# A change to a kernel

A Trainium2 kernel in raw Bass. Each change is traced through the code before it is run; then its result is given, and at the end why.

## The inputs

From the reference program:

~~~python
D_MODEL = 1024
BATCH = 1
SEQ = 512
DEPTH = 1
ATTN_HEADS = 8
ATTN_HEAD_DIM = 64
ATTN_WIDTH = ATTN_HEADS * ATTN_HEAD_DIM
IDX_HEADS = 8
IDX_DIM = 64
TOPK_MAX = 256
Q_BLOCK = 128
REL_BUCKETS = 32
REL_MAX_DISTANCE = 128
RWKV_HEADS = 8
RWKV_HEAD_DIM = 64
RWKV_WIDTH = RWKV_HEADS * RWKV_HEAD_DIM
DECAY_LORA = 64
AAA_LORA = 64
GATE_LORA = 160
FFN_HIDDEN = ((8 * D_MODEL + 3 * 256 - 1) // (3 * 256)) * 256
RMS_EPS = 1e-6
GN_EPS = 64e-5
ATTN_SPLITS = (ATTN_WIDTH, ATTN_WIDTH, ATTN_WIDTH, IDX_HEADS * IDX_DIM, IDX_DIM, IDX_HEADS)
RWKV_SPLITS = (RWKV_WIDTH, RWKV_WIDTH, RWKV_WIDTH, DECAY_LORA, AAA_LORA, GATE_LORA)
ATTN_IN = sum(ATTN_SPLITS)
RWKV_IN = sum(RWKV_SPLITS)
GATE_IN = 2 * D_MODEL
IN_WIDTH = ATTN_IN + RWKV_IN + GATE_IN
_first_inputs = first_inputs
_narrow_inputs = first_inputs
CHUNK = 64
D_RNN = 1280
RNN_HEADS = 20
RNN_HEAD_DIM = D_RNN // RNN_HEADS
CONV_WIDTH = 4
LRU_C = 8.0
D_SGU = 1024
SGU_GROUPS = 8
SGU_BLOCK = 128
N_BRANCH = 2
def setup_inputs(seed=0):
    out = dict(first_inputs(seed))
    for name, value in second_inputs(seed + 1).items():
        if name != "x":
            out[name + "_2"] = value
    for name, value in third_inputs(seed + 2).items():
        if name != "x":
            out[name + "_3"] = value
    return out
def setup_inputs(seed=0):
    import zlib
    import numpy as np
    out = dict(_drawn_inputs(seed))
    spreads = {}
    factors = {'norm_mix_g_2': 2.677,
     'lru_lambda_2': 82.104,
     'a_log_3': 2.977,
     'g_norm_mlp_3': 2.869,
     'conv_w_2': 26.448,
     'conv_b_2': 55.36,
     'lru_w_a_2': 29.344,
     'lru_b_a_2': 64.0,
     'lru_w_x_2': 25.672,
     'lru_b_x_2': 64.0,
     'w_branch_a_2': 8.0}
    for name, (base, spread) in spreads.items():
        noise = np.random.default_rng([zlib.crc32(name.encode()), seed]).standard_normal(out[name].shape)
        drawn = base * np.exp(spread * noise) if base else spread * noise
        out[name] = __import__('jax').numpy.asarray(drawn.astype(out[name].dtype))
    for name, factor in factors.items():
        out[name] = (out[name] * factor).astype(out[name].dtype)
    return out
~~~

## The kernel

This version passes the check below. Parts that the changes do not touch are left out, as marked.

~~~python
from contextlib import ExitStack
import numpy as np
import concourse.bass as bass
from concourse import mybir
F32 = mybir.dt.float32
F32R = mybir.dt.float32r
ALU = mybir.AluOpType
ACT = mybir.ActivationFunctionType
P = 128
T = 512
NT = T // P
D = 1024
DC = D // P
HD = 64
RING = 4
SLAB = DC
LOOK = 2
# ... lines 18 to 30 left out
MERGE_SLABS = {"w_merge1": [8], "w_merge2": [6, 6, 6], "w_merge3": [6, 6]}
GATES = {1: 2, 2: 2, 3: 3}
EARLY_2, EARLY_M, EARLY_L = 7, 5, 8
STAGING = 3
NREL = T + P
BUCKETS = 32
VEC = {}
# ... lines 38 to 78 left out
    for base in (0, 32):
# ... lines 80 to 92 left out
    def up(self, sem):
        self.made[sem.name] = self.made.get(sem.name, 0) + 1
        return 1
    def own(self, sem):
        return self.made[sem.name]
    def next(self, sem, k=1):
        self.seen[sem.name] = self.seen.get(sem.name, 0) + k
        return self.seen[sem.name]
def program(nc, a, out):
    ctx = ExitStack()
    with ctx:
        def twice(name, shape):
            at = nc.sbuf_base
            plain = ctx.enter_context(nc.sbuf_tensor(name, shape, F32))
            return plain, nc.alloc_sbuf_tensor_at(f"{name}_r", shape, F32R, offset=at)
        xh_at = -(-nc.sbuf_base // 32) * 32
        xh = ctx.enter_context(nc.sbuf_tensor("xh", [P, DC, T], F32R))
        xh_plain = nc.alloc_sbuf_tensor_at("xh_plain", [P, DC, T], F32, offset=xh_at)
        x_raw, xl = twice("x_raw", [P, DC, T])
        slab, slab_low = twice("slab", [P, RING, SLAB * P])
        slab_high = ctx.enter_context(nc.sbuf_tensor("slab_high", [P, RING, SLAB * P], F32R))
        staging = ctx.enter_context(nc.sbuf_tensor("staging", [P, STAGING, T], F32))
        cst = ctx.enter_context(nc.sbuf_tensor("cst", [P, NCST], F32))
        vec = ctx.enter_context(nc.sbuf_tensor("vec", [P, NVEC], F32))
# ... lines 117 to 123 left out
        def S(name):
            if name not in sems:
                sems[name] = ctx.enter_context(nc.semaphore(name))
            return sems[name]
        psum_for = {"act": S("psum_for_act"), "dve": S("psum_for_dve"),
                    "act_beside": S("beside_for_act"), "dve_beside": S("beside_for_dve")}
        evac_by = {"act": S("evac_by_act"), "dve": S("evac_by_dve"),
                   "act_beside": S("beside_by_act"), "dve_beside": S("beside_by_dve")}
        landed = [S(f"slab_landed_{i}") for i in range(RING)]
        def W(i, n=1):
            if i >= NW:
                g, k = divmod(i - NW, DC)
                return (x_raw if g else xh_plain)[:, k:k + n, :].rearrange("p c t -> p (c t)")
            return work[:, i * T:(i + n) * T]
        def W3(i, n):
            return W(i, n).rearrange("p (c t) -> p c t", c=n)
        def WR(i, n=1):
            g, k = divmod(i, GROUP)
            assert k + n <= GROUP
            return work_r[g][:, k * T:(k + n) * T]
        def plain(ap):
            return ap.bitcast(F32)
# ... lines 146 to 162 left out
        def feed_forward(up, n_up, down, parts):
            ups = [(up, n_up * sum(parts[:p]), n_up * k, DC) for p, k in enumerate(parts)]
            downs = [(f"{down}_{p}", 0, DC, k) for p, k in enumerate(parts)]
            return [ups[0]] + [x for p in range(1, len(parts)) for x in (ups[p], downs[p - 1])] + [downs[-1]]
        AHEAD_M, AHEAD_L, IN_GDN, FIRST_D = 16, 16, (16, 16), 12
        stream = [("w_in_a", 0, 32, DC), ("w_gates1", 0, 16, DC), ("w_merge1", 0, 8, 0), ("w_out1", 0, DC, DC)]
# ... lines 169 to 180 left out
        merge_slabs = MERGE_SLABS
        def ffn_stages(name, parts):
            order = [("up", 0)] + [x for p in range(1, len(parts)) for x in (("up", p), ("down", p - 1))]
            order += [("down", len(parts) - 1)]
            return [(f"{kind}{name}_{p}", p, kind == "up") for kind, p in order]
        def hidden_at(p):
# ... lines 187 to 192 stand in the diff
                if t < n + nb * DC:
                    j, g = divmod(t - n, nb)
                    return a[f"gates_{block_no}"][j, :, g * T:(g + 1) * T]
                n += nb * DC
# ... lines 197 to 207 left out
        AFTER_ATTENTION = 16
# ... lines 209 to 222 left out
        def _(pe):
            n = Count()
            handed = {"act": 0, "dve": 0, "act_beside": 0, "dve_beside": 0}
            last = [None] * 8
            slabs = [0]
            begun = S("slab_begun")
            def hand(b, who):
                handed[who] += 1
                last[b] = (evac_by[who], handed[who])
                return 1
            def mark(stage):
                handed_at[stage] = dict(handed)
            def product(b, weights, moving, start, stop):
                wh, wl = weights
                mh, ml = moving
                first = pe.matmul(bank[b][:, :], wh, mh, start=start, stop=False)
                pe.matmul(bank[b][:, :], wh, ml, start=False, stop=False)
                end = pe.matmul(bank[b][:, :], wl, mh, start=False, stop=stop)
                return first, end
            def dense(stage, n_slabs, kc, moving, whos, ready):
# ... lines 243 to 247 left out
                def some(i, count, first):
                    for j in range(count):
                        slot = (base + j) % RING
                        pe.wait_ge(S("slab_split"), i * RING + (base + j + 1))
# ... lines 252 to 254 left out
                        else:
                            pe.wait_ge(evac_by[who_of[j]], hand0[who_of[j]] + rank[j] + 1 +
                                       each[who_of[j]] * (i - 1))
                        for k in range(kc):
# ... lines 259 to 261 left out
                            one, ins = product(j, (slab_high[:, slot, at], slab_low[:, slot, at]), moving(k),
                                               k == 0, k == kc - 1)
                            if k == 0:
                                one.then_inc(begun, 1)
# ... lines 266 to 278 left out
            early = [0]
            early_blocks = [None]
            def early_gates(products):
                for _ in range(products):
                    t, k = divmod(early[0], DC)
                    b = t % 4
                    if k == 0:
                        slot = slabs[0] % RING
                        slabs[0] += 1
                        pe.wait_ge(S("slab_split"), slabs[0])
# ... lines 289 to 292 left out
                    one, ins = product(b, (slab_high[:, slot, at], slab_low[:, slot, at]), (xh[:, k, :], xl[:, k, :]),
                                       k == 0, k == DC - 1)
                    if k == 0:
                        one.then_inc(begun, 1)
# ... lines 297 to 299 left out
                    early[0] += 1
            def merge(name, nb, high, low, n_tiles):
                layout = merge_slabs[name]
                mark(name)
                for j in range(DC):
                    at, left, c = -1, 0, 0
                    for g, width in enumerate(n_tiles):
                        b = branch_bank(nb, j, g)
                        if last[b]:
                            pe.wait_ge(*last[b])
                        for k in range(width):
                            fresh = left == 0
                            if fresh:
                                at += 1
                                left, pos = layout[at], 0
                                slot = slabs[0] % RING
                                slabs[0] += 1
                                pe.wait_ge(S("slab_split"), slabs[0])
                            if j == 0:
                                pe.wait_ge(S("branch_split"), n.next(S("branch_split")))
                            col = slice(pos * P, (pos + 1) * P)
                            one, ins = product(b, (slab_high[:, slot, col], slab_low[:, slot, col]),
                                               (WR(high + c), WR(low + c)), k == 0, k == width - 1)
                            pos, left, c = pos + 1, left - 1, c + 1
# ... lines 324 to 329 stand in the diff
                for k, t in enumerate(tiles):
                    if ready is not None:
                        pe.wait_ge(ready, n.next(ready))
                    ins = pe.matmul(bank[b][:, :], lhsT, t, start=(k == 0), stop=(k == len(tiles) - 1))
                ins.then_inc(psum_for[who], hand(b, who))
                return last[b]
            def turn(parts, b, who, row=0):
# ... lines 337 to 341 left out
                ins.then_inc(psum_for[who], hand(b, who))
# ... lines 343 to 345 left out
            def entry(stage):
                high, low = entries[stage][2:4]
                mark(f"{stage}_entry")
                for j in range(RING):
                    slot = slabs[0] % RING
                    slabs[0] += 1
                    pe.wait_ge(S("slab_split"), slabs[0])
                    if last[j]:
                        pe.wait_ge(*last[j])
                    for k in range(DC):
# ... lines 356 to 360 left out
                        one, ins = product(j, (slab_high[:, slot, at], slab_low[:, slot, at]),
                                           (WR(high[k]), WR(low[k])), k == 0, k == DC - 1)
                        if k == 0:
                            one.then_inc(begun, 1)
                    ins.then_inc(psum_for["dve"], hand(j, "dve"))
# ... lines 366 to 374 left out
            def turn_start(x, first):
                pe.wait_ge(S("inverse_start"), n.next(S("inverse_start")))
                waits = []
                for hf in range(2):
                    if last[first + hf]:
                        pe.wait_ge(*last[first + hf])
# ... lines 381 to 385 left out
                    ins.then_inc(psum_for["act"], hand(first + hf, "act"))
                    waits.append([last[first + hf]])
                return waits
            def merge_levels(x, tt, am, off, waits, beside):
# ... lines 390 to 394 left out
                for lv in range(1, 7):
# ... lines 396 to 398 left out
                    for hf in halves:
# ... lines 400 to 414 left out
                        ins.then_inc(psum_for["act"], hand(4 + hf, "act"))
# ... lines 416 to 418 left out
                    for hf in halves:
                        pe.wait_ge(*products[hf])
                        if lv == 6:
# ... lines 422 to 425 left out
                            ins.then_inc(psum_for["dve"], hand(4 + hf, "dve"))
                            waits[hf].append(last[4 + hf])
                            continue
                        for b, lhs, rhs in ((6 + hf, xT, tt), (4 + hf, tt, xT)):
# ... lines 430 to 435 left out
                            ins.then_inc(psum_for["dve"], hand(b, "dve"))
# ... lines 437 to 451 left out
            for b, (at, w) in ((6, (0, T)), (7, (T, P))):
                if last[b]:
                    pe.wait_ge(*last[b])
                pe.matmul(bank[b][0:8, 0:w], W(61)[0:BUCKETS, 0:8], work[0:BUCKETS, 59 * T + at:59 * T + at + w],
                    start=True, stop=True)\
                    .then_inc(psum_for["act"], hand(b, "act"))
# ... lines 458 to 460 left out
            for h in range(8):
                if last[6 + h % 2]:
                    pe.wait_ge(*last[6 + h % 2])
                pe.matmul(bank[6 + h % 2][:, :], C("flip"), W(40 + h), start=True, stop=True)\
                    .then_inc(psum_for["act"], hand(6 + h % 2, "act"))
# ... lines 466 to 494 left out
            def values(g):
# ... lines 496 to 503 left out
                ins.then_inc(psum_for["act"], hand(7, "act"))
# ... lines 505 to 514 left out
            def low_rank(c):
# ... lines 516 to 519 left out
                pe.matmul(bank[4][:, :], wa[0:HD, s], W(28)[0:HD, :], start=True, stop=True)\
                    .then_inc(psum_for["act"], hand(4, "act"))
                if last[5]:
                    pe.wait_ge(*last[5])
                pe.matmul(bank[5][:, :], wa[HD:P, s], W(28)[HD:P, :], start=True, stop=True)\
                    .then_inc(psum_for["act"], hand(5, "act"))
# ... lines 526 to 528 left out
                pe.matmul(bank[6][:, :], g1[0:32, s], W(31)[0:32, :], start=False, stop=True)\
                    .then_inc(psum_for["act"], hand(6, "act"))
# ... lines 531 to 546 left out
            def masked_products(ch, heads):
                cs = slice(ch * P, (ch + 1) * P)
                for h in heads:
# ... lines 550 to 554 left out
                    pe.matmul(bank[b][:, 2 * P:4 * P], W(12 + h // 2)[r, cs], rhs, start=True, stop=True)\
                        .then_inc(psum_for["dve_beside"], hand(b, "dve_beside"))
# ... lines 557 to 562 left out
            def right_side(ch):
# ... lines 564 to 574 left out
                for c, par in pairs:
# ... lines 576 to 578 left out
                    if c == 3:
                        ins.then_inc(psum_for["dve_beside"], hand(par, "dve_beside"))
            def inverse_times(ch):
# ... lines 582 to 590 left out
                ins.then_inc(psum_for["act_beside"], hand(2, "act_beside"))
            def outputs(ch):
# ... lines 593 to 600 left out
                for c, par in pairs:
                    ins = pe.matmul(at(c, par), W(30)[:, cols(c, par)],
                                    W(PRODUCTS[ch % 2] + 2 * c + par)[:, 3 * P:4 * P], start=False, stop=(c == 3))
                    if c == 3:
                        ins.then_inc(psum_for["act_beside"], hand(par, "act_beside"))
            def state(ch):
# ... lines 607 to 613 left out
                ins.then_inc(psum_for["dve_beside"], hand(3, "dve_beside"))
# ... lines 615 to 633 left out
            mark("groupnorm")
            for c in range(4):
                if last[4 + c % 2]:
                    pe.wait_ge(*last[4 + c % 2])
                pe.matmul(bank[4 + c % 2][:, :], pair, W(58 + c), start=True, stop=True)\
                    .then_inc(psum_for["dve"], hand(4 + c % 2, "dve"))
# ... lines 640 to 646 stand in the diff
                    h, l = hidden_at(p)
                    if up:
                        if p == 0:
# ... lines 650 to 652 left out
                    else:
                        dense(stage, DC, parts[p], lambda k: (WR(h + k), WR(l + k)), ["dve"], S("hidden_split"))
# ... lines 655 to 659 left out
            mark("lru")
            for c in range(RC):
                for w, b in ((51, 4), (56, 5)):
                    if last[b]:
                        pe.wait_ge(*last[b])
                    pe.matmul(bank[b][:, :], W(w, 5)[:, c * P:(c + 1) * P], W(21 + c), start=True, stop=True)\
                        .then_inc(psum_for["act"], hand(b, "act"))
            early_gates(EARLY_2 * DC)
            dense("uv", 16, DC, xnk, ["act"], None)
            mark("sgu")
            pe.wait_ge(evac_by["act"], handed["act"])
# ... lines 671 to 679 left out
            for g in range(8):
# ... lines 681 to 686 left out
                ins.then_inc(psum_for["dve"], hand(b, "dve"))
# ... lines 688 to 699 left out
            for h in range(4):
# ... lines 701 to 703 left out
                pe.matmul(bank[5][:, :], sel[0:4, :], W(22)[0:4, :], start=True, stop=True)\
                    .then_inc(psum_for["dve"], hand(5, "dve"))
                for s in range(NT):
                    if last[6 + s % 2]:
                        pe.wait_ge(*last[6 + s % 2])
                    pe.matmul(bank[6 + s % 2][:, s * P:T], W(4 + h)[:, s * P:(s + 1) * P], W(h)[:, s * P:T],
                        start=True, stop=True)\
                        .then_inc(psum_for["dve"], hand(6 + s % 2, "dve"))
                if last[6]:
                    pe.wait_ge(*last[6])
                pe.matmul(bank[6][:, :], sel[0:4, :], W(24)[0:4, :], start=True, stop=True)\
                    .then_inc(psum_for["act"], hand(6, "act"))
                mark(f"floor{h}")
                pe.wait_ge(S("weights_ready"), n.next(S("weights_ready")))
                for lhs, b in ((ones, 5), (None, 4)):
# ... lines 719 to 723 left out
                    ins.then_inc(psum_for["dve"], hand(b, "dve"))
# ... lines 725 to 728 left out
                pe.matmul(bank[7][:, :], ones, W(44), start=True, stop=True).then_inc(psum_for["act"], hand(7, "act"))
            dense("in_l", 16, DC, xnk, ["act"], None)
            pe.wait_ge(S("gla_load"), n.next(S("gla_load"), 16))
            for c in range(4):
                if last[4 + c % 2]:
                    pe.wait_ge(*last[4 + c % 2])
                pe.matmul(bank[4 + c % 2][:, :], W(40)[64:80, c * P:(c + 1) * P], W(16)[64:80, :], start=True,
                    stop=True)\
                    .then_inc(psum_for["act"], hand(4 + c % 2, "act"))
# ... lines 738 to 741 left out
            def weighted_values(h):
# ... lines 743 to 749 left out
                ins.then_inc(psum_for["act"], hand(6, "act"))
            def squares_sum(h):
# ... lines 752 to 754 left out
                pe.matmul(bank[7][:, :], ones, W(42 + h % 2), start=True, stop=True)\
                    .then_inc(psum_for["act"], hand(7, "act"))
# ... lines 757 to 876 left out
        def _(sp):
# ... lines 878 to 882 left out
            begun = S("slab_begun")
            count = 0
            for name, row, slabs, blocks in stream:
                w = a[name]
                if name in merge_slabs:
                    col = 0
                    sizes = merge_slabs[name]
                    for j in range(DC):
                        col = 0
# ... lines 892 to 929 left out
        def _(act):
# ... lines 931 to 938 left out
            def steps_of(stage, n_slabs, body=None, peel=False):
# ... lines 940 to 947 left out
                first = 1 if peel else 0
# ... lines 949 to 959 left out
            early = [0, 0]
# ... lines 961 to 972 left out
            def send_gates(products, until=None):
                ready = early[1] // DC
                early[1] += products
                while early[0] < (ready if until is None else until):
                    send_gate()
# ... lines 978 to 993 left out
            def high_next():
                if to_split[0] < total_slabs:
                    high_part(to_split[0])
                to_split[0] += 1
            def x_tile(stage, c, sem, value):
                x0, _, high, low, sq = entries[stage]
# ... lines 1000 to 1100 left out
            def x_high(c):
                _, _, high, low, _ = entries["in_a"]
                act.wait_ge(S("raw_gained"), n.next(S("raw_gained")))
                act.copy(WR(high[c]), W(low[c])).then_inc(S("raw_high"), n.up(S("raw_high")))
            def x_square(c):
                x0, _, _, _, sq = entries["in_a"]
# ... lines 1107 to 1149 left out
            for h in range(8):
                act.wait_ge(psum_for["act"], n.next(psum_for["act"]))
                act.copy(W(40 + h), bank[6 + h % 2][:, :]).then_inc(S("evac_by_act"), n.up(S("evac_by_act")))
            act.wait_ge(S("qk_normed"), n.next(S("qk_normed"), 8))
            for t in range(NT):
                act.wait_ge(psum_for["act"], n.next(psum_for["act"]))
                act.copy(W(48 + t), bank[4 + t % 2][:, :]).then_inc(evac, n.up(evac))
# ... lines 1157 to 1175 left out
            def turned(g):
                i, h = steps[g]
                act.wait_ge(psum_for["act"], n.next(psum_for["act"]))
                act.copy(W(59 + g % 2)[:, 0:(i + 1) * P], bank[6][:, 0:(i + 1) * P]).then_inc(evac, n.up(evac))
                act.wait_ge(evac, n.own(evac))
            def valued(g):
# ... lines 1182 to 1184 left out
                act.copy(W(32 + h // 2)[r, i * P:(i + 1) * P], bank[7][r, 0:P]).then_inc(evac, n.up(evac))
# ... lines 1186 to 1209 left out
            def low_rank(c):
# ... lines 1211 to 1215 left out
                act.copy(W(36 + c), bank[6][:, :]).then_inc(evac, n.up(evac))
            for c in range(4):
                act.wait_ge(evac_by["dve"], handed_at["key_sums"]["dve"] + c + 1)
# ... lines 1219 to 1238 left out
            def pack_blocks(sources, packed, heads):
                for k, at in enumerate(sources):
                    o = W(packed).rearrange("p (h t) -> p h t", t=HD)[:, k * heads:(k + 1) * heads, :]
                    act.copy(o[0:HD], at[0:HD, :, 0:HD]).then_inc(S("blocks_packed"), n.up(S("blocks_packed")))
                    act.copy(o[HD:P], at[HD:P, :, HD:P]).then_inc(S("blocks_packed"), n.up(S("blocks_packed")))
            two = lambda hf: slice(hf * 256, (hf + 1) * 256)
            def start_copies(x, first):
                for hf in range(2):
                    act.wait_ge(psum_for["act"], n.next(psum_for["act"]))
                    act.copy(W(x)[:, two(hf)], bank[first + hf][:, 0:256]).then_inc(evac, n.up(evac))
            def level_copies(lv, tt):
                r = slice(HD if lv == 6 else 0, P)
                for hf in range(2):
                    act.wait_ge(psum_for["act"], n.next(psum_for["act"]))
                    act.copy(W(tt)[r, two(hf)], bank[4 + hf][r, 0:256]).then_inc(evac, n.up(evac))
            def whole_copies(xT, whole):
                for r in (slice(0, HD), slice(HD, P)):
                    act.copy(whole[r, :, r], W(xT).rearrange("p (h t) -> p h t", t=HD)[r])\
                        .then_inc(S("inverse_whole"), n.up(S("inverse_whole")))
            eight = lambda i: W(i, 2).rearrange("p (h t) -> p h t", h=8)
            for_beside, by_beside = psum_for["act_beside"], evac_by["act_beside"]
            yv = W(58, 4).rearrange("p (c t) -> p c t", c=4)
            def start_chunk(ch):
                act.wait_ge(evac_by["dve_beside"], handed_at[f"products{ch}"]["dve_beside"])
                pack_blocks([W3(PRODUCTS[ch % 2], 8)[:, :, 0:P]], PACKED[ch % 2], 8)
# ... lines 1264 to 1267 left out
            def outputs(ch):
                for par in range(2):
                    r = slice(HD * par, HD * par + HD)
# ... lines 1271 to 1276 stand in the diff
                    level_copies(lv, 52)
                    if ch and lv == 2:
# ... lines 1279 to 1284 stand in the diff
                if ch < NT - 1:
                    start_chunk(ch + 1)
                whole_copies(LEVEL_X[ch % 2] + 1, eight(WHOLE[ch % 2]))
# ... lines 1288 to 1293 stand in the diff
            for c in range(4):
                act.wait_ge(psum_for["act"], n.next(psum_for["act"]))
                act.activation(W(44 + c), bank[6 + c % 2][:, :], ACT.Ln, bias=eps[0.00064], scale=1.0 / HD)\
                    .then_inc(evac, n.up(evac))
# ... lines 1298 to 1314 stand in the diff
                        if j:
                            act.wait_ge(evac_by["dve"], handed_at[name]["dve"] + nb * j)
                        act.dma_start(W(sg + nb * ((j + 1) % 2), nb), a[f"gates_{block_no}"][j + 1])\
                            .then_inc(S(f"gates_back_{(j + 1) % 2}"), 16)
                    act.wait_ge(S(f"gates_back_{j % 2}"), n.next(S(f"gates_back_{j % 2}"), 16))
                    act.activation(W(sg + nb * (j % 2), nb), W(sg + nb * (j % 2), nb), ACT.Sigmoid)\
                        .then_inc(S("sigmoids_ready"), n.up(S("sigmoids_ready")))
                    if j:
                        act.wait_ge(S("merged_ready"), n.next(S("merged_ready")))
                        act.copy(xh[:, j - 1, :], W(merged + j - 1))\
                            .then_inc(S("merged_high"), n.up(S("merged_high")))
# ... lines 1326 to 1333 stand in the diff
                act.activation(W(11 + q), W(11 + q), ACT.Gelu_apprx_tanh).then_inc(S("g_early"), n.up(S("g_early")))
            b0 = tiles("in_b")
            G = W3(13, RC - 2)
            def gelu(i, b):
# ... lines 1338 to 1359 left out
            send_gates(0, 16 + 1)
            for c in range(RC):
                act.activation(W(31 + c), W(31 + c), ACT.Exp, scale=SM(30 + c)).then_inc(chain, n.up(chain))
                if c == RC // 2:
                    send_gates(0, 16 + 2)
            act.wait_ge(chain, n.own(chain))
            for c in range(RC):
                act.activation(W(51 + c), W(31 + c), ACT.Square).then_inc(S("a_square"), n.up(S("a_square")))
                if c == 2:
                    send_gates(0, 16 + 3)
            send_gates(0, 16 + 4)
# ... lines 1371 to 1373 left out
            send_gates(0, 16 + EARLY_2)
# ... lines 1375 to 1395 left out
            for t in range(NT):
                for hf in range(2):
                    act.wait_ge(psum_for["act"], n.next(psum_for["act"]))
                    act.copy(W(37 + 2 * t + hf), bank[6 + hf][:, :]).then_inc(evac, n.up(evac))
# ... lines 1400 to 1404 left out
            act.dma_start(a["x_kept_2"], W3(0, DC)).then_inc(S("x_stored"), 16)
            m0 = tiles("in_m")
            for t in range(18 - RING):
# ... lines 1408 to 1411 left out
                act.copy(W(12 + t if t < 6 else t - 6), bank[t % RING][:, :]).then_inc(evac, 1)
# ... lines 1413 to 1415 left out
            act.wait_ge(evac_by["dve"], handed_at["in_m_entry"]["dve"] + RING)
# ... lines 1417 to 1429 left out
            act.copy(SM(100, 16), bank[4][:, 0:16]).then_inc(evac, n.up(evac))
            act.wait_ge(evac, n.own(evac))
            for t in range(NT):
                act.wait_ge(psum_for["act"], n.next(psum_for["act"]))
                act.copy(W(25 + t), bank[4 + t % 2][:, :]).then_inc(evac, n.up(evac))
# ... lines 1435 to 1440 left out
            for h in range(4):
# ... lines 1442 to 1446 left out
                act.copy(W(41), bank[6][:, :]).then_inc(evac, n.up(evac))
# ... lines 1448 to 1602 left out
        def _(dve):
# ... lines 1604 to 1608 left out
            def x_tile(stage, c):
                x0, _, high, low, sq = entries[stage]
# ... lines 1611 to 1633 left out
            def norm(stage, evictions):
                x0, _, _, _, sq = entries[stage]
# ... lines 1636 to 1671 left out
            def low_parts(first, high, count, has_high, done):
                for c in range(count):
                    dve.wait_ge(has_high, n.next(has_high))
                    dve.tensor_tensor(WR(first + c), W(first + c), plain(WR(high + c)), ALU.subtract)\
                        .then_inc(done, n.up(done))
                dve.wait_ge(done, n.own(done))
# ... lines 1678 to 1704 left out
            def split_hidden(p, h0, i, per, b, first=0):
                h, l = hidden_at(p)
                high, low = [dyn(WR(t, 8).rearrange("p (c t) -> p c t", c=8), i * per + (first + b)) for t in (h, l)]
                raw = dyn(W3(l, 8), i * per + (first + b))
                dve.tensor_copy(high, raw).then_inc(S("hidden_high"), 1)
                dve.wait_ge(S("hidden_high"), i * per + (h0 + b + 1))
                dve.tensor_tensor(low, raw, plain(high), ALU.subtract).then_inc(S("hidden_split"), 1)
# ... lines 1712 to 1730 left out
            def squared_up(stage, p, k):
                first = 0
                if stage in entries:
                    squared_entry(stage)
                    first = RING
                    k -= RING
                a0, h0 = handed_at[stage]["act"], hidden[0]
                low = W3(hidden_at(p)[1], 8)
                s0 = n.made.get(S("hidden_square").name, 0)
                with dve.Fori(0, k // RING) as i:
                    for b in range(RING):
                        dve.wait_ge(evac_by["act"], i * RING + (a0 + b + 1))
                        dve.tensor_tensor(dyn(low, i * RING + (first + b)), W(56 + b), W(56 + b), ALU.mult)\
                            .then_inc(S("hidden_square"), 1)
                        dve.wait_ge(S("hidden_square"), i * RING + (s0 + b + 1))
                        split_hidden(p, h0, i, RING, b, first)
                n.made[S("hidden_square").name] = s0 + k
                hidden[0] += k
            def gated_up(stage, p, k):
                first = 0
                if stage in entries:
                    gated_entry(stage)
                    first = 2
                    k -= 2
                a0, h0, base = handed_at[stage]["act"], hidden[0], handed_at[stage]["dve"]
                low = W3(hidden_at(p)[1], 8)
                with dve.Fori(0, k // 2) as i:
                    for q in range(2):
                        dve.wait_ge(evac_by["act"], i * 2 + (a0 + q + 1))
                        dve.wait_ge(psum_for["dve"], i * 2 + (base + q + 1))
                        dve.tensor_tensor(dyn(low, i * 2 + (first + q)), W(56 + q), bank[2 * q + 1][:, :], ALU.mult)\
                            .then_inc(evac, 1)
                        dve.wait_ge(evac, i * 2 + (base + q + 1))
                        split_hidden(p, h0, i, 2, q, first)
# ... lines 1765 to 1768 left out
            def tail(name, parts, up_tiles, following):
                dve.wait_ge(S("x_back"), n.next(S("x_back"), 16))
# ... lines 1771 to 1777 left out
                        residual_entering(stage, following)
            def merge(name, nb, sg, out_at, tmp):
                def merged_low(j):
# ... lines 1781 to 1791 stand in the diff
                        dve.wait_ge(evac, n.own(evac))
                        if g:
                            sig = S("merged_ready") if g == nb - 1 else chain
                            dve.tensor_tensor(W(out_at + j), W(out_at + j), W(tmp), ALU.add).then_inc(sig, n.up(sig))
                            dve.wait_ge(sig, n.own(sig))
                    if j:
                        merged_low(j - 1)
                merged_low(DC - 1)
            def inverse_start(sources, xT, heads):
# ... lines 1801 to 1808 left out
                dve.tensor_tensor(o, C("block_ident").unsqueeze(1).broadcast_to([P, 8, HD]), o, ALU.subtract)\
# ... lines 1810 to 1812 left out
            def level_update(x):
                for hf in range(2):
                    for t, b in ((x, 6 + hf), (x + 1, 4 + hf)):
                        dve.wait_ge(psum_for["dve"], n.next(psum_for["dve"]))
                        dve.tensor_tensor(W(t)[:, two_of(hf)], W(t)[:, two_of(hf)], bank[b][:, 0:256], ALU.subtract)\
# ... lines 1818 to 1824 left out
            for col, val in ((300, 1e-6), (301, 64e-6), (302, 64e-5), (303, 1.0), (304, 15 * LN2)):
                dve.memset(SM(col), val).then_inc(chain, n.up(chain))
# ... lines 1827 to 1829 left out
            col = lambda name: vec[:, VEC[name][0]:VEC[name][0] + DC]
            dve.tensor_tensor(SM(270, DC), col("fin2"), col("mix3"), ALU.mult).then_inc(chain, n.up(chain))
            for p in range(DC // 2):
                x0, _, high, low, _ = entries["in_a"]
# ... lines 1834 to 1859 left out
            for i in range(1, NT):
                w = (i + 1) * P
                sc = work[:, mask_at[i]:mask_at[i] + w]
                for h in range(8):
                    k += 1
                    dve.wait_ge(evac_by["act"], handed_at["scores"]["act"] + k)
# ... lines 1866 to 1934 left out
            for c in range(4):
                dve.wait_ge(evac_by["act"], handed_at["rwkv"]["act"] + 3 * c + 2)
# ... lines 1937 to 1978 left out
            for_beside, by_beside = psum_for["dve_beside"], evac_by["dve_beside"]
# ... lines 1980 to 1985 left out
            def start_chunk(ch):
                dve.wait_ge(by_beside, n.own(by_beside))
                inverse_start([W3(PRODUCTS[ch % 2], 8)[:, :, 0:P]], LEVEL_X[ch % 2] + 1, 8)
# ... lines 1989 to 1994 left out
            def state(ch):
# ... lines 1996 to 2001 left out
                    dve.tensor_tensor(s3, s3, u3, ALU.add).then_inc(by_beside, n.up(by_beside))
                dve.wait_ge(by_beside, n.own(by_beside))
                dve.tensor_tensor(s3, s3, gg, ALU.mult).then_inc(S("state_ready"), n.up(S("state_ready")))
# ... lines 2005 to 2010 stand in the diff
                        level_update(LEVEL_X[ch % 2])
                    if ch and lv == 1:
                        right_side()
                    if ch and lv == 4:
# ... lines 2015 to 2020 stand in the diff
                coupling_block(eight(WHOLE[ch % 2]))
            right_side()
            for c in range(4):
# ... lines 2024 to 2027 left out
            for c in range(4):
                dve.wait_ge(S("y_rstd"), n.next(S("y_rstd")))
                dve.scalar_tensor_tensor(W(58 + c), W(58 + c), V("lnw", c), W(44 + c), ALU.mult, ALU.mult)\
                    .then_inc(chain, n.up(chain))
                dve.wait_ge(chain, n.own(chain))
# ... lines 2033 to 2042 stand in the diff
            dve.wait_ge(S("x_stored"), 16)
            xr = work[:, 0:RC * 515].rearrange("p (c t) -> p c t", c=RC)
            norm("in_b", scaled(lambda j: W(11 + j // 2) if j % 2 else xr[:, j // 2, 3:515]))
            dve.memset(xr[:, :, 0:3], 0.0).then_inc(chain, n.up(chain))
# ... lines 2047 to 2093 left out
            for c in range(RC):
                dve.wait_ge(evac_by["act"], handed_at["lru"]["act"] + 2 * c + 2)
# ... lines 2096 to 2161 left out
            dve.wait_ge(evac_by["act"], handed_at["c_turned"]["act"])
# ... lines 2163 to 2389 left out
        def _(pool):
# ... lines 2391 to 2394 left out
            def low_parts(n_slabs):
                s0 = done[0]
                n_slabs = min(n_slabs, total_slabs - s0)
                whole, rest = divmod(n_slabs, RING)
                def some(i, count):
                    for j in range(count):
                        slot = (s0 + j) % RING
                        pool.wait_ge(S("slab_high"), i * RING + (s0 + j + 1))
                        pool.tensor_tensor(slab_low[:, slot, :], slab[:, slot, :], plain(slab_high[:, slot, :]),
                                           ALU.subtract).then_inc(S("slab_split"), 1)
                if whole:
                    with pool.Fori(0, whole) as i:
                        some(i, RING)
                if rest:
                    some(whole, rest)
                done[0] += n_slabs
# ... lines 2411 to 2432 left out
            early = [0, 0, 0]
# ... lines 2434 to 2472 left out
            early = [AFTER_ATTENTION] + [AFTER_ATTENTION * DC] * 2
            low_parts(16 - AFTER_ATTENTION)
            early = [16] + [16 * DC] * 2
# ... lines 2476 to 2505 left out
            early = [0, 0, 0]
# ... lines 2507 to 2540 left out
def arrays_of(i):
# ... lines 2542 to 2609 left out
    plain = [_tile(w, slice(c * P, (c + 1) * P)) for c in range(16)]
# ... lines 2611 to 2621 left out
def build(nc, shapes):
    a = {k: nc.dram_tensor(f"in_{k}", s, F32, kind="ExternalInput").ap() for k, s in shapes.items()}
    a["scratch"] = nc.dram_tensor("bias_scratch", (8, NREL), F32, kind="Internal").ap()
    for k, nb in GATES.items():
        a[f"gates_{k}"] = nc.dram_tensor(f"gates_{k}", (DC, P, nb * T), F32, kind="Internal").ap()
# ... lines 2627 to 2639 left out
~~~

## The check

Each version is built for the chip and then run in the instruction-level simulator with its race detector on. The run must end, and the outputs must be finite and agree with the reference within bounds. A version can fail by a data race, a semaphore race, a deadlock, NaN or inf, wrong values, a read of memory that it has not written, or a refusal by the build. The simulator fills memory that was never written with NaN and refuses most reads of bytes that still belong to an earlier tile. The race detector takes semaphore waits and drains, with what follows from them, as order. Queue order serves between TensorE's matmuls and transposes, except in the row-tile case below; on another engine it does not order a compute instruction's write after an earlier compute instruction's read, whatever the distance. It also counts as data races, when nothing orders them, two engines on one PSUM bank and 32-partition quadrant, reads included; two matmuls from different row tiles of one tiling mode into one bank and quadrant; and two Pool instructions in which different Q7 cores both read or both write the same 16 partitions, the cores being counted from each operand's start partition. A wait on an engine's compute instruction covers its earlier compute instructions. Most reads of SBUF or PSUM bytes last written under another tensor's name are refused, padding included.

## Change 1, to the kernel above

~~~diff
--- before.py
+++ after.py
@@ -187,6 +187,12 @@
             return HIDDEN + 16 * (p % 2), HIDDEN + 16 * (p % 2) + 8
         def branch_bank(nb, j, g):
             return (nb * j + g) % 4
+        AHEAD_1 = 4
+        MERGE_1 = [(j, g) for g in range(2) for j in range(AHEAD_1)] + \
+                  [(j, g) for j in range(AHEAD_1, DC) for g in range(2)]
+        HIGH_1 = [48, 49, 50, 51, 20, 21, 22, 23]
+        def merge_1_bank(j, g):
+            return 4 * g + j % 4
         def gate_place(t):
             n = 0
             for block_no, nb in GATES.items():
@@ -324,6 +330,28 @@
                             if fresh:
                                 one.then_inc(begun, 1)
                         ins.then_inc(psum_for["dve"], hand(b, "dve"))
+            def merge_1(low):
+                mark("w_merge1")
+                base, slots = handed["dve"], {}
+                for j, g in MERGE_1:
+                    b = merge_1_bank(j, g)
+                    if last[b]:
+                        pe.wait_ge(*last[b])
+                    if g == 0:
+                        slots[j] = slabs[0] % RING
+                        slabs[0] += 1
+                        pe.wait_ge(S("slab_split"), slabs[0])
+                    for k in range(4):
+                        if j == 0:
+                            pe.wait_ge(S("branch_split"), n.next(S("branch_split")))
+                        c = 4 * g + k
+                        col = slice(c * P, (c + 1) * P)
+                        one, ins = product(b, (slab_high[:, slots[j], col], slab_low[:, slots[j], col]),
+                                           (WR(HIGH_1[c]), WR(low + c)), k == 0, k == 3)
+                        if k == 0 and g == (0 < j < AHEAD_1):
+                            one.then_inc(begun, 1)
+                    ins.then_inc(psum_for["dve"], hand(b, "dve"))
+                    last[b] = (evac_by["dve"], base + 2 * j + g + 1)
             def sum_tiles(tiles, b, who, lhsT, ready=None):
                 if last[b]:
                     pe.wait_ge(*last[b])
@@ -640,7 +668,7 @@
             for c in range(4):
                 sum_tiles([W(40 + c)], 6 + c % 2, "act", pair, S("y_square"))
             early_gates(16 * DC - early[0])
-            merge("w_merge1", 2, 16, 32, [4, 4])
+            merge_1(32)
             def tail(name, low, parts, whos):
                 dense(f"out{name}", DC, DC, lambda k: (xh[:, k, :], WR(low + k)), ["dve"], S("merged_split"))
                 for stage, p, up in ffn_stages(name, parts):
@@ -1271,6 +1299,12 @@
                     act.wait_ge(for_beside, n.next(for_beside))
                     act.copy(yv[r, :, ch * P:(ch + 1) * P], bank[par][r, :].rearrange("p (c t) -> p c t", c=4))\
                         .then_inc(by_beside, n.up(by_beside))
+            def gates_back(block_no, sg, x_from):
+                for s in range(STAGING):
+                    act.wait_ge(S(f"gate_stored_{s}"), 16 * ((early[0] - s + STAGING - 1) // STAGING))
+                act.dma_start(W(sg, GATES[block_no]), a[f"gates_{block_no}"][0]).then_inc(S("gates_back_0"), 16)
+                act.dma_start(W3(0, DC), x_from).then_inc(S("x_back"), 16)
+            send_gates(0, 16)
             start_chunk(0)
             for ch in range(NT):
                 for lv in range(1, 7):
@@ -1279,6 +1313,11 @@
                         inverse_times()
                     if ch and lv == 3:
                         outputs(ch - 1)
+                    if ch == NT - 1 and lv == 4:
+                        for c in range(4):
+                            act.copy(WR(HIGH_1[c]), W(32 + c)).then_inc(S("branch_high"), n.up(S("branch_high")))
+                    if ch == NT - 1 and lv == 5:
+                        high_next()
                 for dst, b in ((28, 0), (29, 1), (30, 2)):
                     act.wait_ge(for_beside, n.next(for_beside))
                     act.copy(W(dst), bank[b][:, :]).then_inc(by_beside, n.up(by_beside))
@@ -1288,6 +1327,7 @@
             inverse_times()
             outputs(NT - 1)
             act.wait_ge(by_beside, n.own(by_beside))
+            gates_back(1, 8, a["x"])
             for c in range(4):
                 act.wait_ge(evac_by["dve"], handed_at["groupnorm"]["dve"] + c + 1)
                 act.activation(W(40 + c), W(58 + c), ACT.Square).then_inc(S("y_square"), n.up(S("y_square")))
@@ -1298,17 +1338,20 @@
                 act.wait_ge(evac, n.own(evac))
             for c in range(4):
                 act.activation(W(44 + c), W(44 + c), ACT.Exp, scale=-0.5).then_inc(S("y_rstd"), n.up(S("y_rstd")))
+            high_next()
             def merge(name, block_no, sg, high, low, n_branch, x_from, merged):
                 nb = GATES[block_no]
-                act.wait_ge(S("branches_ready"), n.next(S("branches_ready")))
-                for s in range(STAGING):
-                    act.wait_ge(S(f"gate_stored_{s}"), 16 * ((early[0] - s + STAGING - 1) // STAGING))
-                act.dma_start(W(sg, nb), a[f"gates_{block_no}"][0]).then_inc(S("gates_back_0"), 16)
-                act.dma_start(W3(0, DC), x_from).then_inc(S("x_back"), 16)
-                for c in range(n_branch):
-                    act.copy(WR(high + c), W(low + c)).then_inc(S("branch_high"), n.up(S("branch_high")))
+                if block_no == 1:
+                    for c in range(4, 8):
+                        act.wait_ge(S("branches_ready"), n.next(S("branches_ready")))
+                        act.copy(WR(HIGH_1[c]), W(low + c)).then_inc(S("branch_high"), n.up(S("branch_high")))
+                else:
+                    act.wait_ge(S("branches_ready"), n.next(S("branches_ready")))
+                    gates_back(block_no, sg, x_from)
+                    for c in range(n_branch):
+                        act.copy(WR(high + c), W(low + c)).then_inc(S("branch_high"), n.up(S("branch_high")))
                 for j in range(DC):
-                    for _ in merge_slabs[name]:
+                    for _ in merge_slabs[name] if block_no > 1 or j >= AHEAD_1 - LOOK else ():
                         high_part(to_split[0])
                         to_split[0] += 1
                     if j + 1 < DC:
@@ -1326,8 +1369,7 @@
                 act.wait_ge(S("merged_ready"), n.next(S("merged_ready")))
                 act.copy(xh[:, DC - 1, :], W(merged + DC - 1))\
                     .then_inc(S("merged_high"), n.up(S("merged_high")))
-            send_gates(0, 16)
-            merge("w_merge1", 1, 8, 16, 32, 8, a["x"], 40)
+            merge("w_merge1", 1, 8, None, 32, 8, None, 40)
             tail("1", PARTS1, silu_up, "in_b", a["x_kept_1"])
             for q in range(2):
                 act.wait_ge(evac_by["dve"], handed_at["in_b_entry"]["dve"] + 2 * q + 2)
@@ -1781,11 +1823,13 @@
                     dve.wait_ge(S("merged_high"), n.next(S("merged_high")))
                     dve.tensor_tensor(WR(out_at + j), W(out_at + j), plain(xh[:, j, :]), ALU.subtract)\
                         .then_inc(S("merged_split"), n.up(S("merged_split")))
+                base = n.next(psum_for["dve"], nb * DC) - nb * DC
                 for j in range(DC):
                     dve.wait_ge(S("sigmoids_ready"), n.next(S("sigmoids_ready")))
                     for g in range(nb):
-                        dve.wait_ge(psum_for["dve"], n.next(psum_for["dve"]))
-                        b = branch_bank(nb, j, g)
+                        first = name == "w_merge1"
+                        dve.wait_ge(psum_for["dve"], base + (MERGE_1.index((j, g)) if first else nb * j + g) + 1)
+                        b = merge_1_bank(j, g) if first else branch_bank(nb, j, g)
                         o = W(out_at + j) if g == 0 else W(tmp)
                         dve.tensor_tensor(o, W(sg + nb * (j % 2) + g), bank[b][:, :], ALU.mult)\
                             .then_inc(evac, n.up(evac))
@@ -2005,6 +2049,10 @@
                 dve.wait_ge(S("state_ready"), n.own(S("state_ready")))
             masked_products(0, range(8))
             start_chunk(0)
+            def branch_low(c):
+                dve.wait_ge(S("branch_high"), n.next(S("branch_high")))
+                dve.tensor_tensor(WR(32 + c), W(32 + c), plain(WR(HIGH_1[c])), ALU.subtract)\
+                    .then_inc(S("branch_split"), n.up(S("branch_split")))
             for ch in range(NT):
                 for lv in range(1, 7):
                     if lv < 6:
@@ -2015,6 +2063,9 @@
                         state(ch - 1)
                     if ch < NT - 1 and lv in HEADS_IN:
                         masked_products(ch + 1, HEADS_IN[lv])
+                    if ch == NT - 1 and lv == 5:
+                        for c in range(4):
+                            branch_low(c)
                 if ch < NT - 1:
                     start_chunk(ch + 1)
                 dve.wait_ge(evac, n.own(evac))
@@ -2033,10 +2084,12 @@
                 dve.scalar_tensor_tensor(W(58 + c), W(58 + c), V("lnb", c), W(16 + c), ALU.add, ALU.add)\
                     .then_inc(chain, n.up(chain))
                 dve.wait_ge(chain, n.own(chain))
-                sig = S("branches_ready") if c == 3 else chain
-                dve.tensor_tensor(W(36 + c), W(58 + c), W(36 + c), ALU.mult).then_inc(sig, n.up(sig))
-                dve.wait_ge(sig, n.own(sig))
-            low_parts(32, 16, 8, S("branch_high"), S("branch_split"))
+                dve.tensor_tensor(W(36 + c), W(58 + c), W(36 + c), ALU.mult)\
+                    .then_inc(S("branches_ready"), n.up(S("branches_ready")))
+                dve.wait_ge(S("branches_ready"), n.own(S("branches_ready")))
+                if c:
+                    branch_low(4 + c - 1)
+            branch_low(7)
             merge("w_merge1", 2, 8, 40, 12)
             tail("1", PARTS1, gated_up, "in_b")
             dve.memset(SM(312), 0.0).then_inc(S("x_ready"), n.up(S("x_ready")))
~~~

### Trace

1. The hunks, in order.
 - Shared tables: `MERGE_1`, `HIGH_1` (tiles 48–51 and 20–23), `merge_1_bank` = 4g + j%4.
 - PE: new `merge_1`; touches banks 0–7, `slab_split`, `branch_split`, `begun`, `psum_for["dve"]`. The call replaces `merge("w_merge1", ...)`.
 - ACT: `gates_back` as a function; `send_gates(0, 16)` moved before `start_chunk(0)`; at chunk 3, copies to `WR(HIGH_1[0..3])` at lv 4 and a `high_next()` at lv 5; `gates_back(1, 8, a["x"])` after `outputs(NT - 1)`; a second `high_next()` after the Exps; `merge` waits `branches_ready` per tile and splits slabs only from j = 2.
 - DVE: `merge` waits on computed counts; `branch_low` for 0–3 at lv 5 and for 4–7 in the groupnorm loop; `branches_ready` raised four times.

2. Product order and counts. `MERGE_1` is (0,0),(1,0),(2,0),(3,0),(0,1),(1,1),(2,1),(3,1),(4,0),(4,1)…(7,1): 16 pairs. DVE still evacuates in (j, g) order. Its wait is `base + MERGE_1.index((j, g)) + 1`: (0,0) gives base+1, (0,1) gives base+5, (1,0) gives base+2, (4,0) gives base+9, (7,1) gives base+16. Each is the count PE reaches with that product, and `n.next(psum_for["dve"], nb * DC)` leaves `seen` 16 higher, so later stages stay aligned. For blocks 2 and 3 the formula `nb * j + g` restores the old sequence.

3. Banks. Could PE overwrite a bank early? `hand` sets `last[b]` by product order, which would be wrong here, but `last[b] = (evac_by["dve"], base + 2 * j + g + 1)` follows. Bank 0 is next used by (4,0) and waits base+1, the evacuation of (0,0). Bank 4 for (4,1) waits base+2, the evacuation of (0,1). Bank 7 for (7,1) waits base+8, the evacuation of (3,1). Each bank holds one open group, k = 0 to 3, so `start` clears no unfinished sum; the Trainium skill's PSUM page says a first matmul clears its whole bank by quadrant, and neighbours lie in other banks. DVE reads the bank matching its pair through `merge_1_bank`. Closed.

4. Slab ring. Slabs M to M+3 stay resident until the g = 1 pass. `begun` for a slab has to mean that all earlier slabs were read. The condition `g == (0 < j < AHEAD_1)`: j = 0 fires at g = 0, j = 1–3 fire at g = 1, j ≥ 4 at g = 0. At (1,1) slab M has had both groups; at (4,0) slab M+3 has. The meaning holds, with eight increments in slab order. MATMULs complete in program order (TensorE page), so the signal is sound.

5. Is there a cycle in filling four slots? Loading M+3 over M−1 needs slab M begun, which is (0,0). That needs `slab_split` for M and `branch_split` 1–4. The latter come from DVE at chunk 3 lv 5, which waits for ACT's copies at lv 4; ACT at lv 4 needs only work of levels up to 4. The `high_next()` at lv 5 takes M+2 if the usual lookahead of 2 stands, needing the last gate slab begun. `AFTER_ATTENTION = 16`, and Pool's `low_parts(16 - AFTER_ATTENTION)` is zero, so all sixteen gate slabs precede the chunks. The second `high_next()`, M+3, follows the Ln and Exp instructions, so PE's `sum_tiles` are already answered and PE can begin M without ACT. No cycle.

6. ACT's merge loop. Splits inside it: j = 2 to 7, six, plus two early ones, eight in all as before. At j = 2, M+4 needs M+1 begun at (1,1), which needs `branch_split` 8; ACT's four copies came before the loop. At j = 5, M+7 needs M+4 begun at (4,0), which needs bank 0 evacuated, hence sigmoid 0, already issued. At j = 7, M+9 needs M+6 begun at (6,0): bank 2 after base+5, sigmoid 2, and the preceding (5,1) on bank 5 after base+4. All earlier. Closed.

7. `send_gates(0, 16)` moved forward. Could ACT wait for gates PE computes only later? PE's `early_gates(16 * DC - early[0])` stands after groupnorm. By step 5 that argument is zero, as all 16 gates lie before the chunks; chunk work also reuses banks 0–3, which unsent gates would hold. The exact `send_gate` lines are left out. Nothing printed blocks it.

8. Branch semaphores. `branches_ready` now rises 4 times, and ACT takes four `n.next`; a later merge takes the fifth on both sides. `branch_high` rises 4 + 4, and DVE takes 8 in order 0–7. PE takes `branch_split` 1–4 at (0,0) and 5–8 at (0,1). In the DVE loop, `branch_low(4)` comes at c = 1, after `branches_ready` 1 was raised at c = 0, and ACT needs only that plus its finished Exps. No circular wait.

9. In-place splits. `branch_low(c)` writes `WR(32 + c)` over `W(32 + c)` after `branch_high`, so ACT's read is over; the same element range is read and written by one instruction. PE reads `WR(32 + c)` after `branch_split`, under the name that wrote it. The removed `low_parts` carried a closing own-wait on `branch_split`, but DVE's next instructions do not read those tiles.

10. Tiles 20–23. The first copy to `WR(20)` follows `branches_ready` 1. The remaining DVE groupnorm lines read `W(58+c)`, `W(44+c)`, `W(16+c)`, `W(36+c)`: none in 20–23. The old high tiles 16–19, still read as `W(16 + c)`, are avoided. Merge output 40–47, tmp 12 and gate tiles 8–11 miss both halves of `HIGH_1`.

11. Tiles 48–51 at chunk 3 lv 4. Printed chunk tiles are 12–15, 28–30, 52, 58–61. `PRODUCTS`, `PACKED`, `LEVEL_X` and `WHOLE` are left out. The copies come after `outputs(2)`, whose `for_beside` waits cover PE's reads of chunk 2's products, so a chunk-2 product set there would be free of those reads. Whether 50–51 serve chunk 3 is not settled by a printed line.

12. Early `gates_back`: DMAs into 0–7 and 8–9. DVE's last `right_side()` precedes PE's `inverse_times` and `outputs`, and ACT waits for those through `for_beside`, so PE and DVE reads of chunk data are ordered before the DMAs. The later printed groupnorm instructions use 16–19, 36–47 and 58–61. `gate_stored` waits cover the DRAM read with `early[0]` = 16. A Pool read of 0–9 outside that chain would not be covered, but no such line is printed.

13. Weighing. Counts, banks, ring and semaphores all close. The riskiest new access is ACT's write of tiles 48–51 during chunk 3, with the early load into 0–9 second; the waits in `outputs` order the printed users of both. What remains is a possible data race with an omitted tile user. The forecast is a pass.

Verdict before the run: it passes the check (chance of passing: 75 in 100).

### Result

The version passed the check.

## Why change 1 passed

A near version deadlocked:

~~~text
DeadlockException: Deadlock detected!
simulate(): machine quiescent with 54 timeline(s) still parked — deadlock:
  core 0 I-14156: parked on SemWait { wait: SyncWait { sync_type: semaphore, id: 112, ant_name: Some("slab_begun"), wait_mode: sem_ge_imm, wait_value: Some(49), wait_reg: None }, receive_overhead_ns: 0 }
  core 0 I-16232: parked on SemWait { wait: SyncWait { sync_type: semaphore, id: 111, ant_name: Some("slab_landed_3"), wait_mode: sem_ge_imm, wait_value: Some(208), wait_reg: None }, receive_overhead_ns: 8 }
[cut]
~~~

From that version to this one:

~~~diff
--- before.py
+++ after.py
@@ -349,5 +349,5 @@
                         one, ins = product(b, (slab_high[:, slots[j], col], slab_low[:, slots[j], col]),
                                            (WR(HIGH_1[c]), WR(low + c)), k == 0, k == 3)
-                        if c == 4:
+                        if k == 0 and g == (0 < j < AHEAD_1):
                             one.then_inc(begun, 1)
                     ins.then_inc(psum_for["dve"], hand(b, "dve"))
@@ -1318,6 +1318,5 @@
                             act.copy(WR(HIGH_1[c]), W(32 + c)).then_inc(S("branch_high"), n.up(S("branch_high")))
                     if ch == NT - 1 and lv == 5:
-                        for _ in range(AHEAD_1 - LOOK):
-                            high_next()
+                        high_next()
                 for dst, b in ((28, 0), (29, 1), (30, 2)):
                     act.wait_ge(for_beside, n.next(for_beside))
@@ -1340,4 +1339,5 @@
             for c in range(4):
                 act.activation(W(44 + c), W(44 + c), ACT.Exp, scale=-0.5).then_inc(S("y_rstd"), n.up(S("y_rstd")))
+            high_next()
             def merge(name, block_no, sg, high, low, n_branch, x_from, merged):
                 nb = GATES[block_no]
~~~

The change is most easily broken in the slab ring. PE runs four g = 0 products before (0,1), so (3,0) needs slab M+3 while M, M+1 and M+2 are still held, and `RING` is 4.

With 32 + 16 slabs ahead of `w_merge1`, M is slab 48 counted from zero and M+3 is slab 51, the thirteenth in slot 3: 13 × 16 = 208. The near run parks on exactly `slab_landed_3` at 208 and `slab_begun` at 49, that is, until slab 48 has begun. The message names no engines; likely SP waits for `slab_begun` and ACT for the landing.

There `if c == 4` raised `begun` for M only at (0,1), behind (3,0), which needs M+3: a cycle. `g == (0 < j < AHEAD_1)` raises it at (0,0), and for j = 1 to 3 at g = 1, after the preceding slab's last read.

The two `high_next()` at lv 5 made a second cycle, and with `LOOK = 2` the one reached first: ACT would wait for slab 51, hence for slab 48's `begun`, before doing the outputs and groupnorm work that PE needs before (0,0). One call now stands after the Exps. Either fix alone was not run. The rule comes from the code and the message: a refill waits for the next slab's `begun`, so that signal must not depend on the refill.

On a chip. No chip run of this version is shown, and a pass in the simulator leaves that open.

The trace in hindsight. Steps 4 and 5 decided it: the first shows where `begun` fires, the second that slab M+3 waits for M to begin and that its split stands after the Exps. The near run's counts 49 and 208 bear out the refill rule that step 5 used. No step's conclusion proved false here, but some details did. Step 1 puts `branch_low` for 4–7 in the groupnorm loop, while `branch_low(7)` stands after it. Step 8 says that ACT needs only `branches_ready` and its finished Exps, which leaves out the second `high_next()` before those copies; by step 5 its wait ends with (0,0), which needs only `branch_split` 1–4, so there is still no cycle. Steps 7, 11 and 12 rested partly on left-out lines (`send_gate`, the product tiles, Pool's reads), and step 5 took the lookahead of 2 as usual. The pass settles, for the simulator, the doubts about an unprinted user of tiles 48–51 or 0–9. Step 13 ranked those tiles above the ring, which the near run shows to be the tighter place.

To carry over. When products are reordered so that several weight slabs stay resident in a ring, check that the signal which frees a slot is raised before the first product that needs the refill. Check also that no engine waits for that refill ahead of work that the signalling engine still needs from it before raising that signal.
